# A change to a kernel

A Trainium2 kernel in raw Bass. Each change is traced through the code before it is run; then its result is given, and at the end why.

## The inputs

From the reference program:

~~~python
D_MODEL = 1024
BATCH = 1
SEQ = 256
DEPTH = 1
N_HEADS_A = 8
N_KV_HEADS_A = 2
HEAD_DIM_A = 64
IDX_HEADS = 8
IDX_DIM = 64
TOPK_MAX = 256
Q_BLOCK = 128
CONV_CH = 512
CONV_WIDTH = 31
N_MEM = 256
MEM_HEADS = 4
MEM_HEAD_DIM = 128
N_BRANCHES = 3
N_GROUPS = 4
EXPERTS_PER_GROUP = 8
N_EXPERTS = N_GROUPS * EXPERTS_PER_GROUP
TOP_K_INNER = 2
D_FF_EXPERT = 256
ROPE_THETA = 10000.0
EPS = 1e-6
SPLIT_SIZES = (
    N_HEADS_A * HEAD_DIM_A,
    N_KV_HEADS_A * HEAD_DIM_A,
    N_KV_HEADS_A * HEAD_DIM_A,
    IDX_HEADS * IDX_DIM,
    IDX_DIM,
    IDX_HEADS,
    2 * CONV_CH,
    MEM_HEADS * MEM_HEAD_DIM,
    N_BRANCHES * D_MODEL,
)
IN_COLS = sum(SPLIT_SIZES)
DEPTH_2 = 2
HEAD_DIM = 64
MIX_WIDTH = D_MODEL
ATT_Q_HEADS = (MIX_WIDTH // 2) // HEAD_DIM
ATT_KV_HEADS = 2
ATT_GROUP = ATT_Q_HEADS // ATT_KV_HEADS
ATT_WIDTH = ATT_Q_HEADS * HEAD_DIM
ATT_KV_WIDTH = ATT_KV_HEADS * HEAD_DIM
WINDOW = 128
BLOCK = 128
RWKV_HEADS = (MIX_WIDTH // 4) // HEAD_DIM
N_MOD = 9
def setup_inputs(seed=0):
    out = dict(first_inputs(seed))
    for name, value in second_inputs(seed + 1).items():
        if name != "x":
            out[name + "_2"] = value
    return out
def setup_inputs(seed=0):
    import zlib
    import numpy as np
    out = dict(_drawn_inputs(seed))
    spreads = {}
    factors = {'b_gate': 8.0,
     'ln_b': 4.933,
     'g_mem': 3.443,
     'g_qm': 8.0,
     'g_km': 3.572,
     'b_re': 8.0,
     'att_q_gain_2': 7.604,
     'att_k_gain_2': 7.569,
     'att_sinks_2': 12.271,
     'rwkv_w_w2_2': 8.0,
     'rwkv_a0_2': 3.63,
     'rwkv_a_w2_2': 4.054,
     'rwkv_k_k_2': 2.67,
     'rwkv_gn_w_2': 3.482,
     'rwkv_gn_b_2': 21.868}
    for name, (base, spread) in spreads.items():
        noise = np.random.default_rng([zlib.crc32(name.encode()), seed]).standard_normal(out[name].shape)
        drawn = base * np.exp(spread * noise) if base else spread * noise
        out[name] = __import__('jax').numpy.asarray(drawn.astype(out[name].dtype))
    for name, factor in factors.items():
        out[name] = (out[name] * factor).astype(out[name].dtype)
    return out
~~~

## The kernel

This version passes the check below. Parts that the changes do not touch are left out, as marked.

~~~python
import math
from contextlib import ExitStack
from dataclasses import dataclass
import numpy as np
import concourse.bass as bass
from concourse import mybir
P = 128
D = 1024
KD = D // P
T = 256
NT = T // P
EPS = 1e-6
# ... lines 13 to 19 left out
N_GROUP = 4
PER_GROUP = N_EXP // N_GROUP
TAPS = 31
LAYERS = 2
D_FF = 2816
CHUNK = 64
SLOTS = 6
SLAB = 2048
RING = 7
ADA_BLOCKS = 9 * D // P
KB = 256
# ... lines 31 to 34 left out
    ones = np.ones((P, P), np.float32)
    p = np.arange(P)
    half = (p[:, None] // 64 == p[None, :] // 64).astype(np.float32)
# ... lines 38 to 61 left out
    small = np.zeros((P, 8), np.float32)
# ... lines 63 to 65 left out
    parts = dict(eye=eye, ones=ones, small=small, half=half, rot=rot, dup0=dup0, dup1=dup1, cos=cos,
                 sin=sin, causal0=causal0, causal1=causal1, window1=window1, strict=strict, incl=incl,
                 reset=reset, before=(p[:, None] < p[None, :]).astype(np.float32),
                 iota=np.tile(p.astype(np.float32), (P, 1)), **{f"level{n}": v for n, v in enumerate(levels)})
# ... lines 70 to 73 left out
    return np.ascontiguousarray(np.concatenate(list(parts.values()), axis=1)), where
# ... lines 75 to 80 left out
SEMAPHORES = {
# ... lines 82 to 105 left out
    "uhi_ready": "the high part of half of a unit's up weights", "dhi_ready": "that of its down weights",
    "gt_hi": "a step's turned activations, high part (or whole, for a gathered tile)",
# ... lines 108 to 116 stand in the diff
    "qka_normed": "queries and key, normed", "rl_used": "rectified logits are used", "qa_roped": "queries, rotated",
    "ka_roped": "key, rotated", "dsa_mask": "the mask of selected keys", "qkm_normed": "memory queries and keys, normed",
# ... lines 119 to 154 left out
    for seg, members in enumerate(kinds):
        here, s0 = [], s
# ... lines 157 to 201 left out
def build(nc, a, out, dbg=None):
    F = mybir.dt.float32
# ... lines 204 to 209 left out
    with ctx:
        def sb(name, shape):
            return ctx.enter_context(nc.sbuf_tensor(name, shape, F))
        S = {name: ctx.enter_context(nc.semaphore(name)) for name in SEMAPHORES}
# ... lines 214 to 221 left out
        ada = sb("ada", [P, LAYERS * 72])
# ... lines 223 to 226 left out
        lora_g = sb("lora_g", [P, LAYERS, T])
        modg = sb("modg", [P, LAYERS * 6, KD])
# ... lines 229 to 234 stand in the diff
        rsB = sb("rsB", [P, 512])
        silu_at = nc.sbuf_base
        silu = sb("silu", [P, 2, T])
        gu = sb("gu", [P, 2, T])
# ... lines 239 to 245 stand in the diff
        region = sb("region", [P, region_n])
        bank = [ctx.enter_context(nc.psum_tensor(f"bank{i}", [P, 512], F)) for i in range(8)]
        def C(name, lo=0, hi=None):
            at, w = CW[name]
            return const[:, at + lo:at + (w if hi is None else hi)]
# ... lines 251 to 263 left out
        B1 = layout(0, memh=(8, T), qi=(4, T), ki=(T,), wi=(NT, 8), ka=(T,), kdup=(2, T), va=(NT, P), qa=(4, T),
                    u=(4, 30 + T), ug=(4, T), y=(4, T), qm=(4, T), km=(4, T), vm=(NT, 512),
                    gate=(24, T), oa=(4, T), amask=(NT, T), score=(NT, T), pick=(NT, T),
# ... lines 267 to 273 left out
        def parts_at(name, shape, offset):
            return nc.alloc_sbuf_tensor_at(name, [P, *shape], FR, offset=offset)
        def over(name, view, shape=(SLAB,)):
            return parts_at(name, shape, region_at + 4 * (view.offset - region[:, 0:1].offset))
        slab_low = [parts_at(f"slab_low{n}", [SLAB], slab_at + 4 * SLAB * n) for n in range(SLOTS)]
        def zone(at, n):
            return region[:, at:at + n]
        def split_zone(name, at, shape):
            return parts_at(name, shape, region_at + 4 * at)
        d_raw = [zone(8 * KB * x, SLAB) for x in range(2)]
# ... lines 284 to 289 stand in the diff
        perm = perm_r[:, :, :].bitcast(F)
        elog = zone(27 * KB, NT * N_EXP).rearrange("p (t e) -> p t e", t=NT)
        second = zone(27 * KB + NT * N_EXP, NT * PER_GROUP).rearrange("p (t e) -> p t e", t=NT)
        permT = zone(28 * KB, (N_GROUP - 1) * T).rearrange("p (i t) -> p i t", i=N_GROUP - 1)
# ... lines 294 to 300 stand in the diff
        gT_lo = [parts_at(f"gT_lo{b}", [2, T], silu_at + 4096 * b + 2048) for b in range(2)]
        gT_few = [nc.alloc_sbuf_tensor_at(f"gT_few{b}", [P, 2, P], F, offset=silu_at + 4096 * b)
                  for b in range(2)]
        act_s, gu_s = lnt[:, 0:T], lnt[:, T:2 * T]
        gu_f = [rsB[:, x * T:(x + 1) * T] for x in range(2)]
# ... lines 306 to 316 stand in the diff
        B2["C1T"] = flat_praw[:, 0:1024].rearrange("p (a b) -> p a b", a=2)
        B2["C2T"] = flat_praw[:, 1024:2048].rearrange("p (a b) -> p a b", a=2)
# ... lines 319 to 392 left out
        ring = []
        for_act, for_dve = [], []
        low_used = []
        up_slab = []
        UNITS, SLOTS_OF = plan()
# ... lines 398 to 405 left out
            return sum(1 for x in UNITS[:u + 1] if x.split)
# ... lines 407 to 413 stand in the diff
                [members[0].halves[0] + r + 2] if r > 2 else []
            return [x for x in h if chained or x <= members[-1].halves[1]]
# ... lines 416 to 418 left out
        GROUPS = [(t, h) for t in range(NT) for h in (0, 1, 4, 5)]
        MEM_GROUPS = [(t, h) for t in range(NT) for h in (0, 2)]
# ... lines 421 to 426 left out
        def _(pe):
            w = Seen()
            n_slab = [0]
            def mm(o, lhsT, rhs, start=False):
                return nc.tensor.matmul(o, lhsT, rhs, start=start, stop=True, skip_group_check=True)
            def product(consumer):
                n = len(ring)
                if n >= RING:
                    who, k = ring[n - RING]
                    if who:
                        pe.wait_ge(S["read_by_" + who], k)
                b = n % RING
                ring.append((consumer, sum(r == consumer for r, _ in ring) + 1))
                if consumer:
                    (for_act if consumer == "act" else for_dve).append(b)
                return bank[b]
# ... lines 443 to 447 left out
            def ring_free(b):
                who, k = next((r for n, r in reversed(list(enumerate(ring))) if n % RING == b), (None, 0))
                if who:
                    pe.wait_ge(S["read_by_" + who], k)
# ... lines 452 to 515 left out
            def keep_warm(n):
                ps = product(None)
                for _ in range(n):
                    mm(ps[:, 0:T], C("ones"), const[:, 0:T], True)
            def norm_sum(kc=KD):
                ps = product("act")
                for j in range(kc):
                    if j % 2 == 0:
                        pe.wait_ge(S["sq"], w("sq"))
                    m = mm(ps[:, 0:T], C("ones"), sq[:, j, :], j == 0)
                m.then_inc(S["for_act"], 1)
# ... lines 527 to 577 left out
            def up_mm(unit, t, s, kc):
# ... lines 579 to 582 left out
                hi = w_hi[h % 3][:, :].rearrange("p (k c) -> p k c", k=4)[:, k, :]
                lo = slab_low[up_slab[h][0]][:, :].rearrange("p (k c) -> p k c", k=4)[:, k, :]
                if unit.kind == "few":
                    cols = slice((unit.group - 1) * P, unit.group * P)
                    a_hi, a_lo = hg_hi[:, kc, cols], hg_lo[:, kc, cols]
                else:
                    cols = slice(t * P, (t + 1) * P)
# ... lines 590 to 594 left out
            def ffn_mm(unit, j, s, kc):
                h = unit.halves[j]
                if kc == 0:
                    pe.wait_ge(S["ulo_ready"], h + 1)
                hi = w_hi[h % 3][:, :].rearrange("p (k c) -> p k c", k=KD)[:, kc, :]
                lo = slab_low[up_slab[h][0]][:, :].rearrange("p (k c) -> p k c", k=KD)[:, kc, :]
                for ab in range(2):
                    o, cols = place(s)[:, ab * T:(ab + 1) * T], slice(ab * P, (ab + 1) * P)
                    mm(o, hi[:, cols], h_hi[:, kc, :], kc == 0 and ab == 0)
# ... lines 604 to 609 stand in the diff
                    n_slab[0] += 1
                    up_slab.append((slot, w(f"slab{slot}_in", 16)))
                    slab_end.append(half_used(h))
            def bank_free(s, seg):
# ... lines 614 to 617 left out
                if unit.kind == "ffn":
                    pe.wait_ge(S["gut"], old + 1)
# ... lines 620 to 735 left out
            def ffn(seg):
                quiet()
# ... lines 738 to 760 stand in the diff
                while len(ring) % RING:
                    ring.append((None, 0))
            pe.wait_ge(S["const_in"], w("const_in", 16))
            def to_features(src, sem):
                pe.wait_ge(S[sem], w(sem, 16))
                for kc in range(0, KD, 2):
# ... lines 767 to 770 left out
                    m.then_inc(S["for_act"], 1)
            def to_columns(n):
                ps = product("act")
                transpose(ps[:, 0:ROW_COUNTS[n]], rows[n][0:ROW_COUNTS[n], :]).then_inc(S["for_act"], 1)
# ... lines 775 to 937 left out
            for group in ((0, 1), (2,)):
# ... lines 939 to 942 left out
                m.then_inc(S["for_act"], 1)
# ... lines 944 to 950 left out
            m.then_inc(S["for_dve"], 1)
# ... lines 952 to 962 stand in the diff
                    key_value()
                    short = projection(hT, 4, "act")
# ... lines 965 to 970 left out
                    m.then_inc(S["for_act"], 1)
# ... lines 972 to 1135 left out
                    for b in range(KD):
# ... lines 1137 to 1142 left out
                                   j == 0)
# ... lines 1144 to 1151 stand in the diff
            for t in range(NT):
                for x in range(2):
# ... lines 1154 to 1157 left out
                    m.then_inc(S["for_act"], 1)
        @block.scalar
        def _(act):
# ... lines 1161 to 1164 left out
            def tables(name):
                if table[0] != name:
                    nc.scalar.preload_act_table_set(name)
                    table[0] = name
            LNEXP, SIG, SILU = "natural_log_exp_and_others", "sigmoid_and_others", "silu_and_others"
            def take():
                act.wait_ge(S["for_act"], w("for_act"))
                return bank[next(banks)]
# ... lines 1173 to 1175 left out
            def link(ins):
                ins.then_inc(S["act_step"], 1)
                act.wait_ge(S["act_step"], w("act_step"))
# ... lines 1179 to 1184 left out
            def rsqrt_of(ps_ap, dst, scale, bias, sem=None):
                n = ps_ap.shape[-1]
                if "rs" in w.n:
                    act.wait_ge(S["rs"], w.n["rs"])
                w("rs")
                ins = nc.scalar.activation(lnt[:, 0:n], ps_ap, ACT.Ln, scale=scale, bias=bias)
                read(ins)
                act.wait_ge(S["read_by_act"], w.n["read_by_act"])
                if "rs" in started:
                    act.wait_ge(S["rs_used"], w("rs_used"))
                started.add("rs")
                nc.scalar.activation(dst, lnt[:, 0:n], ACT.Exp, scale=-0.5).then_inc(S[sem], 1)
# ... lines 1197 to 1200 left out
            def norm(glu_next=False, parts=None, shift=None):
                tables(LNEXP)
                for x in range(0, KD, 2):
                    act.wait_ge(S["x_ready"], w("x_ready", 2))
                    nc.scalar.activation(sq[:, x:x + 2, :], xT[:, x:x + 2, :], ACT.Square).then_inc(S["sq"], 1)
                rsqrt_of(take()[:, 0:T], rsB[:, 0:T], 1.0 / D, C("small", 0, 1), "rs")
                if glu_next:
                    split_h(shift=shift)
                else:
                    split_h(parts)
                    split_slab(mix_hi, 2)
# ... lines 1212 to 1255 left out
            def up_high(h):
# ... lines 1257 to 1261 left out
                nc.scalar.activation(w_hi[h % 3][:, :], slab[slot][:, :], ACT.Copy).then_inc(S["uhi_ready"], 1)
            def down_high(unit):
# ... lines 1264 to 1266 left out
                if k >= 0:
                    act.wait_ge(S["down_done"], k + 1)
                nc.scalar.activation(d_hi[x][:, :], d_raw[b], ACT.Copy).then_inc(S["dhi_ready"], 1)
            low_slabs = iter(low_used)
            def split_slab(w_hi, k):
# ... lines 1272 to 1290 stand in the diff
                def turned_high(s):
# ... lines 1292 to 1294 left out
                    if unit.u >= 2:
                        act.wait_ge(S["down_done"], unit.u - 1)
                    src = place(s)[:, 0:T].rearrange("p (a b) -> p a b", a=2)
                    dst = gT_hi[b][:, :, t * P:(t + 1) * P] if unit.split else gT_few[b][:, :, :]
                    nc.scalar.activation(dst, src, ACT.Copy).then_inc(S["gt_hi"], 1)
                def copy_y(i):
                    act.wait_ge(S["down_done"], next(u.u for u in members if u.group == i and u.x == 7) + 1)
                    if i > 1:
                        act.wait_ge(S["scattered"], i - 1)
# ... lines 1304 to 1308 left out
                for unit, t, s, pending in SLOTS_OF[0]:
# ... lines 1310 to 1323 left out
                    if s == 0:
                        act.wait_ge(S["c_in"], 16)
                        nc.scalar.activation(c_act, c_act, ACT.Silu).then_inc(S["c_act"], 1)
                up_high(members[-1].halves[1] + 3)
                copy_y(N_GROUP - 1)
            def ffn(seg, chained):
                tables(SILU)
                members = [u for u in UNITS if u.seg == seg]
                s0, h0 = members[0].steps[0], members[0].halves[0]
                def hidden_high(s):
                    unit = unit_of(s)
                    b, j = unit.u % 2, s - unit.steps[0]
# ... lines 1336 to 1346 stand in the diff
                        up_high(h)
# ... lines 1348 to 1432 left out
            def gate(c):
                evac(B1["gate"][:, c, :], func=ACT.Sigmoid, bias=col("b_gate", c))
# ... lines 1435 to 1478 left out
            for t in range(NT):
                m = nc.scalar.activation(route("e21", t, 1), route("e8", t, 8)[:, 1:2], ACT.Exp,
                                         bias=route("nv1", t, 1))
# ... lines 1482 to 1490 left out
            evac(permT[:, 2, :])
# ... lines 1492 to 1499 stand in the diff
                    split_slab(mix_hi, k)
# ... lines 1501 to 1585 left out
                nc.scalar.activation(sq[:, 0:2, :], V["W"], ACT.Square).then_inc(S["yc_sq"], 1)
                rsqrt_of(take()[:, 0:512], rsB[:, 0:512], 1.0 / 64, C("small", 1, 2), "rs")
                act.wait_ge(S["mix_ready"], l + 1)
# ... lines 1589 to 1595 stand in the diff
                    evac(hT[:, 4 * t + 2 * x:4 * t + 2 * x + 2, :].rearrange("p a b -> p (a b)"), 512)
            act.wait_ge(S["read_by_act"], w.n["read_by_act"])
# ... lines 1598 to 1602 left out
        def _(dve):
# ... lines 1604 to 1606 left out
            def take():
                dve.wait_ge(S["for_dve"], w("for_dve"))
                return bank[next(banks)]
# ... lines 1610 to 1612 left out
            def step(ins):
                ins.then_inc(S["dve_step"], 1)
                w("dve_step")
            def later(k=0):
                dve.wait_ge(S["dve_step"], w.n["dve_step"] - k)
            def link(ins):
                step(ins)
                later()
            def norm(src, gain, dst, sem="hn", bias=None, split=False, hi=h_hi, lo=h_lo):
                dve.wait_ge(S["rs"], w("rs"))
                for j in range(KD + 3):
                    if j < KD:
                        ins = V_.scalar_tensor_tensor(dst[:, j, :], src[:, j, :], gain(j), rsB[:, 0:T],
                                                      ALU.mult, ALU.mult)
                        if bias is None:
                            ins.then_inc(S[sem], 1)
                        else:
                            step(ins)
                    if bias is not None and 1 <= j <= KD:
                        later(1 if j < KD else 0)
                        V_.tensor_scalar(dst[:, j - 1, :], dst[:, j - 1, :], bias(j - 1), None, ALU.add)\
                            .then_inc(S[sem], 1)
                    if j == KD:
                        dve.wait_ge(S[sem], w(sem, KD))
                        dve.sem_inc(S["rs_used"], 1)
                    if split and j >= 3:
                        dve.wait_ge(S["h_high"], w("h_high"))
                        V_.tensor_tensor(lo[:, j - 3, :], hT[:, j - 3, :], hi[:, j - 3, :].bitcast(F),
                                         ALU.subtract).then_inc(S["h_split"], 1)
            def router_low(first, end):
                for j in range(first, end):
# ... lines 1644 to 1661 stand in the diff
                slot = up_slab[h][0]
                dve.wait_ge(S["uhi_ready"], h + 1)
                V_.tensor_tensor(slab_low[slot][:, :], slab[slot][:, :], w_hi[h % 3][:, :].bitcast(F), ALU.subtract)\
                    .then_inc(S["ulo_ready"], 1)
# ... lines 1666 to 1670 left out
            def scale_rs(dst, gain_col, nb):
                dve.wait_ge(S["rs"], w("rs"))
# ... lines 1673 to 1720 left out
            def attend(groups, *args, **kw):
                scaled, probabilities = attention(groups, *args, **kw)
# ... lines 1723 to 1732 left out
            def ada_piece(seg, p):
                l, c0, _, rate = ADA_PLAN[seg]
                o, r = 72 * l + c0 + p, p % (2 * rate)
                part = (ffn_ada if seg else moe_ada)[r]
# ... lines 1737 to 1743 stand in the diff
                    else:
                        dve.wait_ge(S[name], k)
                    if gate is None:
# ... lines 1747 to 1756 stand in the diff
                def hidden(s):
                    unit = unit_of(s)
                    t = s - unit.steps[0]
                    dve.wait_ge(S["silu_ready"], s + 1)
                    if s:
                        dve.wait_ge(S["tr_done"], s)
                    c = route("cfull", t, 8)[:, unit.x:unit.x + 1] if unit.kind == "full" else \
                        cg[:, (unit.group - 1) * 8 + unit.x:(unit.group - 1) * 8 + unit.x + 1]
                    V_.scalar_tensor_tensor(gu_s, act_s, c, place(s)[:, T:2 * T], ALU.mult, ALU.mult)\
                        .then_inc(S["gut"], 1)
                def turned_low(s):
# ... lines 1768 to 1772 left out
                    cols = slice(t * P, (t + 1) * P)
# ... lines 1774 to 1784 left out
                for unit, t, s, pending in SLOTS_OF[0]:
                    use = ada_slot(0, s)
                    if s == 1:
                        dve.wait_ge(S["c_act"], w("c_act"))
# ... lines 1789 to 1798 left out
                    if unit is not None and s == unit.steps[-1]:
                        up_low(unit.halves[1] + 2)
# ... lines 1801 to 1808 stand in the diff
                def hidden(s):
                    dve.wait_ge(S["silu_ready"], s + 1)
# ... lines 1811 to 1816 stand in the diff
                    dve.wait_ge(S["gt_hi"], s + 1)
                    V_.tensor_tensor(gT_lo[b][:, j, :], gu_f[s % 2], gT_hi[b][:, j, :].bitcast(F), ALU.subtract)\
                        .then_inc(S["gt_lo"], 1)
                for unit, j, s, pending in SLOTS_OF[seg]:
                    r = s - s0
# ... lines 1822 to 1828 stand in the diff
                        up_low(h)
# ... lines 1830 to 1838 left out
                        ada_piece(seg, p)
# ... lines 1840 to 1846 stand in the diff
                dve.wait_ge(S["ada_step"], ada_before(1 + 2 * l if 0 in parts else 2 + 2 * l))
                made = slice(at + lo, at + lo + n)
                link(V_.tensor_tensor(ada[:, made], ada[:, made], b_ada[:, made], ALU.add))
                for s in parts:
                    tile, ga, _ = par_at(("g_ffn1_2", "g_mix_2", "g_ffn2_2")[s], l)
                    link(V_.scalar_tensor_tensor(modg[:, l * 6 + s, :],
                                                 ada[:, at + (3 * s + 1) * 8:at + (3 * s + 2) * 8],
                                                 1.0, tile[:, ga:ga + 8], ALU.add, ALU.mult))
                    f = 1.0 if s == 1 else 0.5
# ... lines 1856 to 1861 stand in the diff
            norm(memT, lambda j: col("g_mem", j), B1["memh"], "memh")
# ... lines 1863 to 1948 left out
            both = [(own, g) for g in range(len(GROUPS))] + [(mem, g) for g in range(len(MEM_GROUPS))]
# ... lines 1950 to 1957 left out
                    merge(1 if i <= len(GROUPS) else 0, d)
# ... lines 1959 to 1965 stand in the diff
                        read(V_.tensor_tensor(xT[:, d, :], xT[:, d, :], ps[:, 0:T], ALU.add))
                    else:
# ... lines 1968 to 1973 stand in the diff
                step(V_.memset(route2(nm, n), PAD))
# ... lines 1975 to 2064 left out
            for l in range(LAYERS):
                V = B2
                gain = lambda s, l=l: (lambda j: modg[:, l * 6 + s, j:j + 1])
                shift = lambda s, l=l: (lambda j: ada[:, 72 * l + 3 * s * 8 + j:72 * l + 3 * s * 8 + j + 1])
# ... lines 2069 to 2076 stand in the diff
                for k in range(2, MIX_SLABS):
                    mix_low(l, k)
# ... lines 2079 to 2083 left out
                link(V_.tensor_tensor(V["ysh"], V["praw"][:, :, 0:T], V["praw"][:, :, 1:1 + T], ALU.subtract))
# ... lines 2085 to 2096 left out
                    step(V_.tensor_tensor_scan(V["cs"][:, c, :], C("reset"), V["sw"][:, c, :], 0.0, ALU.mult, ALU.add))
# ... lines 2098 to 2104 left out
                    step(V_.tensor_scalar(V["ysh"][:, 2 + c, :], V["aa"][:, c, :], 1.0, col("rwkv_k_a_2", c, l),
                                          ALU.subtract, ALU.mult))
                later()
                link(V_.scalar_tensor_tensor(k_, V["ysh"][:, 2:4, :], 1.0, k_, ALU.add, ALU.mult))
                for c in range(2):
                    step(V_.scalar_tensor_tensor(V["ysh"][:, c, :], r_[:, c, :], col("rwkv_r_k_2", c, l),
                                                 k_[:, c, :], ALU.mult, ALU.mult))
# ... lines 2112 to 2142 left out
                            link(V_.tensor_tensor(off, V["AT"][:, g, :].rearrange("p (a b) -> p a b", a=4),
                                                  b3(C("level0"), 4), ALU.mult))
                            link(V_.tensor_tensor(TT, b3(C("eye"), 4), off, ALU.subtract))
                            dve.sem_inc(S["tt_ready"], 1)
                            link(V_.tensor_tensor(off, V["AT"][:, g, :].rearrange("p (a b) -> p a b", a=4),
                                                  b3(C("level1"), 4), ALU.mult))
# ... lines 2149 to 2157 left out
                            read(V_.tensor_tensor(V["Tm"][:, g, :], V["Tm"][:, g, :], ps[:, :], ALU.subtract))
                        ps = take()
                        read(V_.tensor_tensor(V["TT"][:, g, :], V["TT"][:, g, :], ps[:, :], ALU.subtract))
                        if lev < 5:
                            link(V_.tensor_tensor(V["off"][:, g, :].rearrange("p (a b) -> p a b", a=4),
                                                  V["AT"][:, g, :].rearrange("p (a b) -> p a b", a=4),
                                                  b3(C(f"level{lev + 1}"), 4), ALU.mult))
# ... lines 2165 to 2207 left out
                dve.wait_ge(S["rs"], w("rs"))
# ... lines 2209 to 2218 left out
                dve.sem_inc(S["mix_ready"], 1)
# ... lines 2220 to 2227 stand in the diff
        @block.sync
        def _(sp):
            w = Seen()
            n_slab = [0]
            def before(n):
                if n >= SLOTS:
                    name, k = slab_end[n - SLOTS]
                    sp.wait_ge(S[name], k)
# ... lines 2236 to 2256 left out
            def stream(members, source, gate_sem=None):
# ... lines 2258 to 2262 left out
                for n, unit in enumerate(members):
                    up_load(unit, source(unit, "up"))
                    if n == 1 and gate_sem:
                        sp.wait_ge(S[gate_sem], w(gate_sem))
# ... lines 2267 to 2270 left out
            def ada_loads(unit):
# ... lines 2272 to 2275 left out
                s0, before_ = first.steps[0], ada_before(unit.seg)
                for r in range(UNITS[unit.u - 1].steps[0] - s0 + 1, unit.steps[0] - s0 + 1):
# ... lines 2278 to 2283 stand in the diff
                            sp.wait_ge(S["ada_step"], before_ + p - 2 * rate + 1)
                        elif before_:
                            sp.wait_ge(S["ada_step"], before_)
# ... lines 2287 to 2289 left out
                        sp.dma_start((moe_ada if unit.seg == 0 else ffn_ada)[x], src).then_inc(S[f"ada_in{x}"], 16)
            first_c = CW["half"][0]
            sp.dma_start(const[:, 0:first_c], a["const"][:, 0:first_c]).then_inc(S["const_in"], 16)
            sp.dma_start(xin, a["x"][0].rearrange("(t p) d -> p t d", p=P)).then_inc(S["x_in"], 16)
            w_in = a["w_in"][0]
            matrix(w_in, 768, 512)
            sp.dma_start(memin, a["mem"][0].rearrange("(t p) d -> p t d", p=P)).then_inc(S["mem_in"], 16)
# ... lines 2297 to 2384 left out
~~~

## The check

Each version is built for the chip and then run in the instruction-level simulator with its race detector on. The run must end, and the outputs must be finite and agree with the reference within bounds. A version can fail by a data race, a semaphore race, a deadlock, NaN or inf, wrong values, a read of memory that it has not written, or a refusal by the build. The simulator fills memory that was never written with NaN and refuses most reads of bytes that still belong to an earlier tile. The race detector takes semaphore waits and drains, with what follows from them, as order. Queue order serves between TensorE's matmuls and transposes, except in the row-tile case below; on another engine it does not order a compute instruction's write after an earlier compute instruction's read, whatever the distance. It also counts as data races, when nothing orders them, two engines on one PSUM bank and 32-partition quadrant, reads included; two matmuls from different row tiles of one tiling mode into one bank and quadrant; and two Pool instructions in which different Q7 cores both read or both write the same 16 partitions, the cores being counted from each operand's start partition. A wait on an engine's compute instruction covers its earlier compute instructions. Most reads of SBUF or PSUM bytes last written under another tensor's name are refused, padding included.

## Change 1, to the kernel above

~~~diff
--- before.py
+++ after.py
@@ -108,9 +108,12 @@
     "hg_high": "the high part of a chunk of the gathered h", "y_copied": "half of a group's output, on chip",
     "tok_ready": "h by tokens",
     "h_high": "the high part of a chunk of the normalised residual",
+    "raw_high": "the high part of a shift, or of a chunk of the scaled residual", "raw_sq": "two chunks of its squares",
     "ulo_ready": "the low part of half of a unit's up weights", "dlo_ready": "that of its down weights",
     "gt_lo": "a step's turned activations, low part", "hg_low": "a chunk of the gathered h, low part",
     "h_split": "both parts of a chunk of the normalised residual",
+    "raw_split": "both parts of a shift, or of a chunk of the scaled residual", "mod_ready": "a part's gain and shift",
+    "sq_sum": "its squares, added to two chunks", "raw_gate": "the gate half of a step of the scaled residual, normalised",
     "dve_step": "a step of its own chains", "hn": "a chunk of the normalised residual",
     "memh": "a chunk of the normalised memory", "memh_all": "all of it, its source is free",
     "rs_used": "the reciprocal norms are used", "ki_normed": "index key, normed", "idx_roped": "index queries and key",
@@ -229,6 +232,7 @@
         xT = sb("xT", [P, KD, T])
         hT_at = nc.sbuf_base
         hT = sb("hT", [P, KD, T])
+        sb("hT_more", [P, 2 * KD])
         sq_at = nc.sbuf_base
         sq = sb("sq", [P, KD, T])
         lnt = sb("lnt", [P, 512])
@@ -239,7 +243,7 @@
         rows = [silu[:, 0, 0:P]] + [gu[:, n // 2, (n % 2) * P:(n % 2 + 1) * P] for n in range(4)] \
             + [silu[:, 1, 0:P]]
         gT_more = sb("gT_more", [P, 4 * T])
-        tiny = sb("tiny", [P, 192])
+        tiny = sb("tiny", [P, 184])
         ids = ctx.enter_context(nc.sbuf_tensor("ids", [1, 8], mybir.dt.int32))
         region_n = 25616
         region_at = (nc.sbuf_base + 31) // 32 * 32
@@ -284,6 +288,7 @@
         d_low = [split_zone(f"d_low{x}", 8 * KB * x, [SLAB]) for x in range(2)]
         d_hi = [split_zone(f"d_hi{x}", (16 + 8 * x) * KB, [SLAB]) for x in range(2)]
         w_hi = [split_zone(f"w_hi{x}", (32 + 8 * x) * KB, [SLAB]) for x in range(3)]
+        raw_hi, raw_lo = split_zone("raw_hi", 88 * KB, [KD, T + 2]), parts_at("raw_lo", [KD, T + 2], hT_at)
         h_hi, h_lo = split_zone("h_hi", 56 * KB, [KD, T]), split_zone("h_lo", 64 * KB, [KD, T])
         GS = (N_GROUP - 1) * P
         perm_r = split_zone("perm_r", 24 * KB, [NT, GS])
@@ -294,7 +299,7 @@
         hg_hi, hg_lo = split_zone("hg_hi", 72 * KB, [KD, GS]), split_zone("hg_lo", 84 * KB, [KD, GS])
         htok_hi, htok_lo = parts_at("htok_hi", [NT, D], sq_at), split_zone("htok_lo", 16 * KB, [NT, D])
         y_few = sq[:, 4:8, :].rearrange("p a b -> p (a b)")
-        c_act = zone(96 * KB, D)
+        c_act = zone(96 * KB + 2 * KD, D)
         moe_ada = [hT[:, 4 * x:4 * x + 4, :].rearrange("p a b -> p (a b)") for x in range(2)]
         ffn_ada = [zone((72 + 4 * x) * KB, D) for x in range(4)]
         gT_hi = [parts_at(f"gT_hi{b}", [2, T], silu_at + 4096 * b) for b in range(2)]
@@ -306,11 +311,12 @@
         B2 = layout(0, q=(4, T), k=(T,), kdup=(2, T), v=(NT, P), praw=(8, 1 + T),
                     pm=(8, T), W=(2, T), gB=(2, T), sw=(2, T), csp=(2, T), Winv=(2, T), Wprev=(2, T), aa=(2, T),
                     kk=(2, T), al=(2, T), be=(2, T), kap=(2, T), rho=(2, T), bon=(2, T),
-                    ysh=(8, T), AT=(2, 512), BT=(2, 512), Tm=(2, 512), TT=(2, 512), off=(2, 512),
+                    AT=(2, 512), BT=(2, 512), Tm=(2, 512), TT=(2, 512), off=(2, 512),
                     M1=(2, 512), R=(T,), state=(2, P), cb=(2, T), cc=(2, T), ch=(2, T), cu=(2, 2 + T),
-                    cs=(2, T))
+                    cs=(2, T), ysh=(8, T))
+        assert B2["cs"].offset + 2 * T <= region[:, 88 * KB:].offset
         B2["o"], B2["cy"] = B2["q"], B2["ch"]
-        assert B2["cs"].offset + 2 * T <= c_act.offset
+        assert B2["ysh"].offset + KD * T <= c_act.offset
         for n, name in enumerate(("vt", "bt", "kt", "negU")):
             B2[name] = B2["ysh"][:, 2 * n:2 * n + 2, :]
         flat_praw = B2["praw"].rearrange("p a b -> p (a b)")
@@ -407,7 +413,16 @@
         def unit_of(s):
             return next(u for u in UNITS if s in u.steps)
         def place(s):
-            return bank[s % (2 if unit_of(s).seg == 0 else 4)]
+            seg = unit_of(s).seg
+            if seg and s == SLOTS_OF[seg][0][2] + 2:
+                return bank[4]
+            return bank[s % (2 if seg == 0 else 4)]
+        def raw_place(s0, x, ab):
+            return bank[(s0 + ((0, 3), (1, 2))[x][ab]) % 4][:, 0:T + 2]
+        def twice(v):
+            return v.unsqueeze(2).to_broadcast([P, KD, 2])
+        def shift_col(x, ab):
+            return tiny[:, 152 + 2 * x + ab:153 + 2 * x + ab]
         def next_halves(seg, r, chained):
             members = [u for u in UNITS if u.seg == seg]
             h = [members[0].halves[0] + 3, members[0].halves[0] + 4] if r == 2 else \
@@ -604,6 +619,25 @@
                     mm(o, hi[:, cols], h_lo[:, kc, :])
                     m = mm(o, lo[:, cols], h_hi[:, kc, :])
                 return m
+            def raw_mm(unit, x, s0, kc):
+                h = unit.halves[x]
+                if kc == 0:
+                    pe.wait_ge(S["ulo_ready"], h + 1)
+                hi = w_hi[h % 3][:, :].rearrange("p (k c) -> p k c", k=KD)[:, kc, :]
+                lo = slab_low[up_slab[h][0]][:, :].rearrange("p (k c) -> p k c", k=KD)[:, kc, :]
+                for ab in range(2):
+                    o, cols = raw_place(s0, x, ab), slice(ab * P, (ab + 1) * P)
+                    mm(o, hi[:, cols], raw_hi[:, kc, :], kc == 0)
+                    mm(o, hi[:, cols], raw_lo[:, kc, :])
+                    m = mm(o, lo[:, cols], raw_hi[:, kc, :])
+                return m
+            def raw_norm_sum(seg):
+                while len(ring) % RING != 6:
+                    ring.append((None, 0))
+                ps = product("act")
+                pe.wait_ge(S["sq_sum"], seg)
+                mm(ps[:, 0:T], C("ones"), sq[:, 0, :], True)
+                mm(ps[:, 0:T], C("ones"), sq[:, 1, :]).then_inc(S["for_act"], 1)
             def slabs_of(unit):
                 for h in unit.halves:
                     slot = n_slab[0] % SLOTS
@@ -738,23 +772,35 @@
                 members = [u for u in UNITS if u.seg == seg]
                 s0 = members[0].steps[0]
                 w("hn", KD)
-                for unit, j, s, pending in SLOTS_OF[seg][:-1]:
+                slabs_of(members[0])
+                pe.wait_ge(S["raw_split"], w("raw_split"))
+                for kc in range(KD // 2):
+                    pe.wait_ge(S["raw_split"], w("raw_split"))
+                    for x in range(2):
+                        raw_mm(members[0], x, s0, kc)
+                for x in range(2):
+                    for kc in range(KD // 2, KD):
+                        if x == 0:
+                            pe.wait_ge(S["raw_split"], w("raw_split"))
+                        m = raw_mm(members[0], x, s0, kc)
+                    m.then_inc(S["up_done"], 1)
+                    if x == 0:
+                        raw_norm_sum(seg)
+                for unit, j, s, pending in SLOTS_OF[seg][2:-1]:
                     if j == 0:
                         slabs_of(unit)
-                    if s == s0:
-                        for kc in range(KD):
-                            pe.wait_ge(S["h_split"], w("h_split"))
-                            for x in range(2):
-                                m = ffn_mm(unit, x, s + x, kc)
-                                if kc == KD - 1:
-                                    m.then_inc(S["up_done"], 1)
-                    if s <= s0 + 1:
-                        continue
+                    if s == s0 + 3:
+                        pe.wait_ge(S["gut"], s0 + 1)
                     bank_free(s, seg)
                     for kc in range(KD):
+                        if s == s0 + 2:
+                            pe.wait_ge(S["h_split"], w("h_split"))
                         m = ffn_mm(unit, j, s, kc)
                         if kc == KD - 1:
                             m.then_inc(S["up_done"], 1)
+                    if s == s0 + 3:
+                        pe.wait_ge(S["gut"], s0 + 3)
+                        ring_free(6)
                     if j:
                         down(UNITS[unit.u - 1])
                 down(members[-1])
@@ -952,11 +998,11 @@
             moe()
             for l in range(LAYERS):
                 for part in range(2):
-                    norm_sum()
-                    keep_warm(6)
                     if part == 0:
                         ffn(1 + 2 * l)
                         continue
+                    norm_sum()
+                    keep_warm(6)
                     V = B2
                     w("hn", KD)
                     project_split(range(12), mix_hi, m_hi, m_lo, paced=True)
@@ -1144,8 +1190,6 @@
                         m.then_inc(S["for_dve"], 1)
                         if b % 2:
                             used("for_dve")
-                norm_sum()
-                keep_warm(6)
                 ffn(2 + 2 * l)
             for i in range(KD):
                 pe.wait_ge(S["x_ready_pe"], w("x_ready_pe"))
@@ -1272,19 +1316,31 @@
                 slot, there = next(low_slabs)
                 act.wait_ge(S[f"slab{slot}_in"], there)
                 nc.scalar.activation(w_hi[k % 3][:, :], slab[slot][:, :], ACT.Copy).then_inc(S["phi_ready"], 1)
-            def split_h(h_hi=h_hi, shift=None):
+            def split_h(h_hi=h_hi, shift=None, src=hT):
                 for j in range(KD):
                     act.wait_ge(S["hn"], w("hn"))
                     if shift is None:
                         ins = nc.scalar.activation(h_hi[:, j, :], hT[:, j, :], ACT.Copy)
                     else:
-                        ins = nc.scalar.activation(h_hi[:, j, :], hT[:, j, :], ACT.Identity, bias=shift(j))
+                        ins = nc.scalar.activation(h_hi[:, j, :], src[:, j, :], ACT.Identity, bias=shift(j))
                     ins.then_inc(S["h_high"], 1)
             def silu_of(s):
                 act.wait_ge(S["up_done"], s + 1)
                 if s:
                     act.wait_ge(S["gut"], s)
                 nc.scalar.activation(act_s, place(s)[:, 0:T], ACT.Silu).then_inc(S["silu_ready"], 1)
+            def raw_norm(seg, gain, shift):
+                tables(LNEXP)
+                act.wait_ge(S["mod_ready"], seg)
+                nc.scalar.activation(raw_hi[:, :, T:T + 2], twice(shift), ACT.Copy).then_inc(S["raw_high"], 1)
+                for d in range(KD):
+                    act.wait_ge(S["x_ready"], w("x_ready"))
+                    nc.scalar.activation(raw_hi[:, d, 0:T], xT[:, d, :], ACT.Copy, scale=gain[:, d:d + 1])\
+                        .then_inc(S["raw_high"], 1)
+                for x in range(0, KD, 2):
+                    nc.scalar.activation(sq[:, x:x + 2, :], xT[:, x:x + 2, :], ACT.Square).then_inc(S["raw_sq"], 1)
+                rsqrt_of(take()[:, 0:T], rsB[:, T:2 * T], 1.0 / D, C("small", 0, 1), "rs")
+                split_h(shift=lambda j: shift[:, j:j + 1], src=sq)
             def moe():
                 tables(SILU)
                 members = [u for u in UNITS if u.seg == 0]
@@ -1336,11 +1392,14 @@
                     act.wait_ge(S["gut"], s + 1)
                     act.wait_ge(S["down_done"], unit.u - 1)
                     nc.scalar.activation(gT_hi[b][:, j, :], gu_f[s % 2], ACT.Copy).then_inc(S["gt_hi"], 1)
+                def raw_silu(x):
+                    act.wait_ge(S["raw_gate"], w("raw_gate"))
+                    nc.scalar.activation(act_s, act_s, ACT.Silu, bias=shift_col(x, 0)).then_inc(S["silu_ready"], 1)
                 for unit, j, s, pending in SLOTS_OF[seg]:
                     r = s - s0
                     ahead = next_halves(seg, r, chained)
                     for x in pending:
-                        silu_of(x)
+                        raw_silu(x - s0) if x < s0 + 2 else silu_of(x)
                     if unit is None:
                         tables(LNEXP)
                     for h in ahead[:1]:
@@ -1492,8 +1551,7 @@
             moe()
             for l in range(LAYERS):
                 V = B2
-                shift = lambda s, l=l: (lambda j: ada[:, 72 * l + 3 * s * 8 + j:72 * l + 3 * s * 8 + j + 1])
-                norm(glu_next=True, shift=shift(0))
+                raw_norm(1 + 2 * l, modg[:, l * 6, :], ada[:, 72 * l:72 * l + 8])
                 ffn(1 + 2 * l, False)
                 act.wait_ge(S["ada_step"], ada_before(2 + 2 * l))
                 for k in range(2):
@@ -1589,7 +1647,7 @@
                 first = next(u for u in UNITS if u.seg == 2 + 2 * l)
                 for h in range(first.halves[0], first.halves[0] + 3):
                     up_high(h)
-                norm(glu_next=True, shift=shift(2))
+                raw_norm(2 + 2 * l, modg[:, l * 6 + 2, :], ada[:, 72 * l + 48:72 * l + 56])
                 ffn(2 + 2 * l, l < LAYERS - 1)
             for t in range(NT):
                 for x in range(2):
@@ -1644,18 +1702,32 @@
                     dve.wait_ge(S["h_high"], w("h_high"))
                     V_.tensor_tensor(h_lo[:, j, :], hT[:, j, :], h_hi[:, j, :].bitcast(F), ALU.subtract)\
                         .then_inc(S["h_split"], 1)
+            def raw_shift(shift):
+                dve.wait_ge(S["raw_high"], w("raw_high"))
+                V_.tensor_tensor(raw_lo[:, :, T:T + 2], twice(shift), raw_hi[:, :, T:T + 2].bitcast(F),
+                                 ALU.subtract).then_inc(S["raw_split"], 1)
+            def raw_low(d, gain):
+                dve.wait_ge(S["raw_high"], w("raw_high"))
+                V_.scalar_tensor_tensor(raw_lo[:, d, 0:T], xT[:, d, :], gain[:, d:d + 1],
+                                        raw_hi[:, d, 0:T].bitcast(F), ALU.mult, ALU.subtract)\
+                    .then_inc(S["raw_split"], 1)
+            def raw_squares():
+                dve.wait_ge(S["raw_sq"], w("raw_sq", KD // 2))
+                link(V_.tensor_tensor(sq[:, 0:4, :], sq[:, 0:4, :], sq[:, 4:8, :], ALU.add))
+                V_.tensor_tensor(sq[:, 0:2, :], sq[:, 0:2, :], sq[:, 2:4, :], ALU.add).then_inc(S["sq_sum"], 1)
             def norm_dense(gain, shift):
+                rs = rsB[:, T:2 * T]
                 dve.wait_ge(S["rs"], w("rs"))
                 for j in range(KD + 2):
                     if j < KD:
-                        V_.scalar_tensor_tensor(hT[:, j, :], xT[:, j, :], gain(j), rsB[:, 0:T], ALU.mult, ALU.mult)\
+                        V_.scalar_tensor_tensor(sq[:, j, :], xT[:, j, :], gain[:, j:j + 1], rs, ALU.mult, ALU.mult)\
                             .then_inc(S["hn"], 1)
                     if j == KD:
                         dve.wait_ge(S["hn"], w("hn", KD))
                         dve.sem_inc(S["rs_used"], 1)
                     if j >= 2:
                         dve.wait_ge(S["h_high"], w("h_high"))
-                        V_.scalar_tensor_tensor(h_lo[:, j - 2, :], hT[:, j - 2, :], shift(j - 2),
+                        V_.scalar_tensor_tensor(h_lo[:, j - 2, :], sq[:, j - 2, :], shift[:, j - 2:j - 1],
                                                 h_hi[:, j - 2, :].bitcast(F), ALU.add, ALU.subtract)\
                             .then_inc(S["h_split"], 1)
             def up_low(h):
@@ -1737,7 +1809,7 @@
                 dve.wait_ge(S[f"ada_in{r}"], w(f"ada_in{r}", 16))
                 V_.scalar_tensor_tensor(part, part, 1.0, c_act, ALU.mult, ALU.mult, accum_out=ada[:, o:o + 1])\
                     .then_inc(S["ada_step"], 1)
-            def add_output(seg, gate, name, k):
+            def add_output(seg, gate, name, k, gain=None):
                 for x in range(4):
                     if x < 3:
                         dve.wait_ge(S["bank_done"], 3 * seg + x + 1)
@@ -1747,10 +1819,15 @@
                         V_.tensor_tensor(xT[:, 2 * x:2 * x + 2, :], xT[:, 2 * x:2 * x + 2, :],
                                          bank[4 + x][:, :].rearrange("p (a b) -> p a b", a=2), ALU.add)\
                             .then_inc(S["x_ready"], 2)
-                        continue
-                    for d in (2 * x, 2 * x + 1):
+                    for d in (2 * x, 2 * x + 1) if gate is not None else ():
                         V_.scalar_tensor_tensor(xT[:, d, :], bank[4 + x][:, (d % 2) * T:(d % 2 + 1) * T], gate(d),
                                                 xT[:, d, :], ALU.mult, ALU.add).then_inc(S["x_ready"], 1)
+                    if gain is not None and x:
+                        raw_low(2 * x - 2, gain)
+                        raw_low(2 * x - 1, gain)
+                if gain is not None:
+                    raw_low(KD - 2, gain)
+                    raw_low(KD - 1, gain)
                 dve.wait_ge(S["x_ready"], w("x_ready", KD))
             def moe():
                 members = [u for u in UNITS if u.seg == 0]
@@ -1801,8 +1878,11 @@
                     for p in use:
                         ada_piece(0, p)
                 up_low(members[-1].halves[1] + 3)
+                modulation(0, (0,))
+                raw_shift(ada[:, 0:8])
                 copy_y(N_GROUP - 1)
-                add_output(0, None, "scattered", N_GROUP - 1)
+                add_output(0, None, "scattered", N_GROUP - 1, modg[:, 0, :])
+                raw_squares()
             def ffn(seg, gate, chained, mixer=None):
                 members = [u for u in UNITS if u.seg == seg]
                 s0 = members[0].steps[0]
@@ -1811,6 +1891,19 @@
                     if s - 2 >= s0:
                         dve.wait_ge(S["gt_lo"], low_steps(s - 2))
                     V_.tensor_tensor(gu_f[s % 2], act_s, place(s)[:, T:2 * T], ALU.mult).then_inc(S["gut"], 1)
+                def raw_hidden(s):
+                    x, rs = s - s0, rsB[:, T:2 * T]
+                    dve.wait_ge(S["up_done"], s + 1)
+                    if x:
+                        dve.wait_ge(S["gut"], s)
+                    for ab in range(2):
+                        step(V_.tensor_copy(shift_col(x, ab), raw_place(s0, x, ab)[:, T:T + 1]))
+                    later()
+                    V_.tensor_tensor(act_s, raw_place(s0, x, 0)[:, 0:T], rs, ALU.mult).then_inc(S["raw_gate"], 1)
+                    link(V_.tensor_tensor(gu_s, raw_place(s0, x, 1)[:, 0:T], rs, ALU.mult))
+                    dve.wait_ge(S["silu_ready"], s + 1)
+                    V_.scalar_tensor_tensor(gu_f[x], gu_s, shift_col(x, 1), act_s, ALU.add, ALU.mult)\
+                        .then_inc(S["gut"], 1)
                 def hidden_low(s):
                     unit = unit_of(s)
                     b, j = unit.u % 2, s - unit.steps[0]
@@ -1822,7 +1915,7 @@
                     use = ada_slot(seg, r)
                     ahead = next_halves(seg, r, chained)
                     for x in pending:
-                        hidden(x)
+                        raw_hidden(x) if x < s0 + 2 else hidden(x)
                     for p in use[:1]:
                         ada_piece(seg, p)
                     for h in ahead[:1]:
@@ -1840,7 +1933,14 @@
                 if mixer is not None:
                     for k in range(2):
                         mix_low(mixer, k)
-                add_output(seg, gate, "down_done", members[-1].u + 1)
+                l = seg // 2
+                if seg % 2 or l == LAYERS:
+                    add_output(seg, gate, "down_done", members[-1].u + 1)
+                    return
+                modulation(l, (0,))
+                raw_shift(ada[:, 72 * l:72 * l + 8])
+                add_output(seg, gate, "down_done", members[-1].u + 1, modg[:, l * 6, :])
+                raw_squares()
             def modulation(l, parts):
                 at = 72 * l
                 _, lo, n, _ = ADA_PLAN[2 * l + (0 not in parts)]
@@ -1856,6 +1956,7 @@
                     link(V_.tensor_scalar(modg[:, l * 6 + 3 + s, :],
                                           ada[:, at + (3 * s + 2) * 8:at + (3 * s + 3) * 8],
                                           1.0, f, ALU.add, ALU.mult))
+                dve.sem_inc(S["mod_ready"], 1)
             dve.wait_ge(S["params"], w("params"))
             link(V_.memset(B1["u"][:, :, 0:30], 0.0))
             norm(xT, lambda j: col("g_mix", j), hT)
@@ -1959,7 +2060,7 @@
             for d in range(KD):
                 merge(2, d)
             dve.sem_inc(S["merged"], 1)
-            def residual(gate):
+            def residual(gate, gain=None):
                 for d in range(KD):
                     ps = take()
                     if gate is None:
@@ -1968,6 +2069,10 @@
                         read(V_.scalar_tensor_tensor(xT[:, d, :], ps[:, 0:T], gate(d), xT[:, d, :],
                                                      ALU.mult, ALU.add))
                     dve.sem_inc(S["x_ready"], 1)
+                    if gain is not None and d:
+                        raw_low(d - 1, gain)
+                if gain is not None:
+                    raw_low(KD - 1, gain)
                 w("x_ready", KD)
             residual(None)
             for nm, n in (("gpad", 16), ("list1", 8), ("list2", 8)):
@@ -2069,8 +2174,7 @@
                 gate = lambda s, l=l: (lambda j: modg[:, l * 6 + 3 + s, j:j + 1])
                 def flat(nm):
                     return V[nm].rearrange("p a b -> p (a b)")
-                modulation(l, (0,))
-                norm_dense(gain(0), shift(0))
+                norm_dense(modg[:, l * 6, :], ada[:, 72 * l:72 * l + 8])
                 ffn(1 + 2 * l, gate(0), False, l)
                 modulation(l, (1, 2))
                 norm(xT, gain(1), hT, bias=shift(1), split=True, hi=m_hi, lo=m_lo)
@@ -2220,8 +2324,10 @@
                 first = next(u for u in UNITS if u.seg == 2 + 2 * l)
                 for h in range(first.halves[0], first.halves[0] + 3):
                     up_low(h)
-                residual(gate(1))
-                norm_dense(gain(2), shift(2))
+                raw_shift(ada[:, 72 * l + 48:72 * l + 56])
+                residual(gate(1), modg[:, l * 6 + 2, :])
+                raw_squares()
+                norm_dense(modg[:, l * 6 + 2, :], ada[:, 72 * l + 48:72 * l + 56])
                 ffn(2 + 2 * l, gate(2), l < LAYERS - 1)
             for i in range(KD):
                 dve.sem_inc(S["x_ready_pe"], 1)
@@ -2278,6 +2384,8 @@
                     for p in ada_slot(unit.seg, r):
                         if p == 0 and unit.seg == 0:
                             sp.wait_ge(S["tok_ready"], w("tok_ready"))
+                        if p == 0 and unit.seg == 2:
+                            sp.wait_ge(S["sq_sum"], unit.seg)
                         if p == 0 and unit.seg == 1:
                             sp.wait_ge(S["up_done"], s0)
                         if p >= 2 * rate:
~~~

### Trace

1. Hunks in order.
- Semaphores added: raw_high, raw_sq, raw_split, mod_ready, sq_sum, raw_gate.
- SBUF: `hT_more` (16 floats) placed after `hT`; `tiny` cut from 192 to 184; `raw_hi` at 88 KB of the region, `raw_lo` at `hT_at`; `c_act` moved up by 16 floats.
- B2: `ysh` moved last.
- PSUM: `place` sends step s0+2 to bank 4; `raw_place` spreads two steps over banks 0-3; `shift_col` lies in tiny 152-155.
- PE: `raw_mm`, `raw_norm_sum` (bank 6), a rebuilt start of `ffn`; norm_sum and keep_warm removed before `ffn`.
- ACT: `split_h(src=)`, `raw_norm`, `raw_silu`.
- DVE: `raw_shift`, `raw_low`, `raw_squares`, `norm_dense` into sq, `add_output` and `residual` with gain, `raw_hidden`, modulation moved earlier.
- SP: seg 2 waits sq_sum before its first ada load.

2. Do the sizes fit? `raw_lo` holds 8·258 = 2064 floats; hT plus hT_more is 2048+16 = 2064. `raw_hi` runs 22528 to 24592, and c_act starts at 24576+16 = 24592 and ends at 25616 = `region_n`. The arena grows by 16−8 = 8 floats, 32 bytes; the full total cannot be formed. Users of tiny past 184 are left out.

3. B2 by the printed shapes, if packed: `bon` ends at 12808, AT starts there, M1 ends at 18952, cb 19464, cc 19976, ch 20488, cu 21000, cs 21516 to 22028, ysh 22028 to 24076. Both asserts hold (22028 ≤ 22528, 24076 ≤ 24592). New overlap: ch, which is also `cy`, and cs now lie under `ffn_ada` (18432 to 22528). Could a seg 2 ada load overwrite cy while PE still reads it? SP now waits `sq_sum` ≥ 2 at p == 0, which DVE raises after `residual` has taken all eight products; later p follow on the SP queue. That closes it. The places of `mix_hi`, `m_hi` and `m_lo` against the moved names are left out.

4. Is `raw_hi` written over live `hg_lo` (21504 to 24576) at the end of moe? ACT's `copy_y(N_GROUP - 1)` waits down_done of the last few unit, so PE's up products are finished. `raw_lo` over `moe_ada`: `modulation(0, (0,))` first waits ada_step for every piece. For seg 2, ysh lies under raw_hi; its use ends before the mixer output that ACT awaits with mix_ready, though the last reads are left out.

5. Counts. raw_high: 1 shift + 8 chunks by ACT; DVE takes 1 in `raw_shift`, 8 in `raw_low`. raw_split: 9 raised; PE waits once, then four, then four with x == 0. mod_ready: moe gives 1, `modulation(0,(1,2))` 2, the end of seg 2 gives 3, `modulation(1,(1,2))` 4, matching raw_norm's seg 1 to 4. sq_sum runs 1 to 4 likewise. x_ready: eight single waits per raw_norm against eight increments, by two in moe. Every byte of raw_hi and raw_lo is written under its own name before PE reads it.

6. Can the new waits form a cycle? At the end of moe DVE stops in `raw_shift` before its own copy_y. ACT must reach raw_norm; its last copy_y waits down_done and scattered 2, both already served by earlier work. In `add_output`, raw_low(0) waits on ACT, which needs only x_ready from x = 0. In seg 2, ACT does three up_high, then raw_norm; DVE does three up_low, then raw_shift. PE reaches raw_norm_sum needing sq_sum, which needs raw_sq, which needs only x_ready. ACT's take follows raw_sq. SP's new wait comes in the ada loads of a unit after the first; ACT needs halves of the first two units. The interleaving inside `stream` is partly left out, but `residual` depends on no ada load of seg 2.

7. PSUM, with s0 = 40 (group 0: 8 units by 2 steps; three few groups by 8). Raw x=0 uses banks 0 and 3, x=1 banks 1 and 2. Step 42 goes to bank 4. Step 43 uses bank 3, and PE waits gut 41, when DVE has finished raw step 40. Steps 44, 45 and 46 reuse banks 0, 1, 2; `gut` old+1 with old = s−4 gives 41, 42, 43, enough for each, though old is set in an unseen line. Bank 4 becomes a down bank in the first `down`, at step 43: PE first waits `gut` s0+3, when DVE has finished step 42, and `ring_free(6)`, when ACT's Ln has read the norm. Before step 42 writes bank 4, `h_split` places it after add_output's read of that bank.

8. Does gut s0+3 stall for ever? Step 42's product is issued before it, and ACT and DVE process it without down of unit 0; up_high of h0+5 waits for half h0+2, beside any wait in its left-out lines. hidden_high asks down_done unit.u−1, met for the first two units. No cycle appears.

9. In seg 2, by raw_split alone, raw_mm could start while `residual` still reads later products from ring banks. PE passes raw_split after raw_low(0), with d ≥ 2 perhaps unread in banks 0-3. `quiet()` stands first in ffn and should hold PE until ring readers finish, but its body is left out. The PSUM page reports that two engines on one bank and quadrant are an error, so this rests on quiet.

10. rsB: rs sits in rsB[T:2T], also `gu_f[1]`. raw_hidden(x=1) writes gu_f[1] after `link` on the gu_s product, which covers both reads of rs. norm_dense reads rs earlier and waits hn for all eight. x=0 writes gu_f[0], not rs. Parity: raw uses gu_f[x], the rest gu_f[s % 2]; s0 = 40, 62, 84, 106 are even (11 units of 2), so they agree.

11. lnt: DVE writes act_s after `rs`, hence after ACT's Exp read lnt. For x=1 it waits gut s, so its earlier read of act_s and gu_s is finished. The shift columns are waited for by `later()` before raw_gate, so ACT's bias and DVE's scalar are fresh; the VectorE page warns that a scalar which the next op reads with no wait is stale.

12. sq: y_few lies there, but the squares follow all x_ready, whose last pair follows scattered 3. norm_dense overwrites sq[0:2] after rs, hence after PE's two ones products. The ring is padded to 6, then one entry makes it a multiple of 7; bank 6 was read by add_output before sq_sum.

13. Values: W·(gain·x)·rs + W·shift, the shift carried in column T, equals the old W·(gain·x·rs + shift). Hi/lo parts are formed from the same product. N = 258 fits a bank. Each DVE operation takes one PSUM tensor. Silu's table is loaded in ffn after the LNEXP work.

14. Nothing printed leads to a failure. The riskiest accesses are PE's early raw products in seg 2, held by `quiet()`, and step s0+2 in bank 4, closed by `pe.wait_ge(S["gut"], s0 + 3)`. Remaining doubt: the moved B2 names against unseen mixer zones, which would show as a data race. The forecast is a pass.

Verdict before the run: it passes the check (chance of passing: 73 in 100).

### Result

The version passed the check. It also gave the right result on a Trainium2 chip.

## Why change 1 passed

A near version failed with a data race:

~~~text
RaceCondition: Single-core race (core 0)
WRITE(region) without proper synchronization with prior op READ(region) which is PE instruction #4854, but this WRITE is only synchronized with PE instructions through #4847. The current op is SDMA packets on HWDGE queue of SP (qSPDynamicHW) engines 0,1,2,3,4,5,6,7,8,9,10,11,12,13,14,15 (#267 on engine 0).
Prior Instruction I-5755 :  PE Matmult out=[dt.float32@bank6_set:[[512, 128], [1, 256]]] in=[dt.float32@region_set+20488:[[25616, 128], [1, 256]], dt.float32@slab4_set+1536:[[2048, 128], [1, 128]]] start_tensor_calc=False stop_tensor_calc=True tile_size=(128, 128) tile_position=(0, 0) 
[cut]
~~~

From that version to this one:

~~~diff
--- before.py
+++ after.py
@@ -2385,4 +2385,6 @@
                         if p == 0 and unit.seg == 0:
                             sp.wait_ge(S["tok_ready"], w("tok_ready"))
+                        if p == 0 and unit.seg == 2:
+                            sp.wait_ge(S["sq_sum"], unit.seg)
                         if p == 0 and unit.seg == 1:
                             sp.wait_ge(S["up_done"], s0)
~~~

The easiest place to break is the layout hunk, which moves `ysh` to the end of `B2`. Each name from `AT` to `cs` drops by 2048 floats, so `ch`, also `B2["cy"]`, goes from 22536 to 20488. `ffn_ada` covers 18432 to 22528, and its tile x = 2 covers 20480 to 21504, so a block for segment 2's modulation now lands on `cy`.

The near version lacks only this wait:
`if p == 0 and unit.seg == 2:`
`sp.wait_ge(S["sq_sum"], unit.seg)`

Its message names a PE read of `region_set+20488`, exactly where `cy` starts, 256 floats wide, and a later write by SP's DMA queue, ordered with PE only through #4847 while the read is #4854. The written address is not printed; likely it is `ffn_ada[2]`.

The wait holds because DVE raises `sq_sum` to 2 in `raw_squares()`, after `residual(gate(1), ...)` has done `take()` for all eight mixer products. Each take waits on the PE, and by the check's rule such a wait covers earlier PE instructions. Later loads follow the p == 0 wait in SP's program order. For the first four loads of segment 2 the older `ada_step` wait orders DVE's use of these tiles, not PE's read of `cy`. Before the move, `cy` began 8 floats past `ffn_ada`'s end, which protected it there.

The trace in hindsight. The forecast was right. Step 3 decided it: it placed `ch` at 20488, the address in the message, and closed it with the `sq_sum` wait. One false count there: "New overlap: ch, which is also `cy`, and cs". `cu`, 21000 to 21516, also newly lies under `ffn_ada`; it stood at 23048 before. So do the first 500 floats of `ysh`, 22028 to 22528, which stood at 12808 before; step 3 names neither.

Step 14 ranked the early raw products and bank 4 as riskiest, though the near run shows the `cy` overlap was the place that needed a new line.

Steps resting on left-out lines: 2 (users of `tiny`, the full total), 3 (mixer zones), 4 (last reads of `ysh`), 6 (`stream`), 7 (`old`, s0 = 40), 8 (`up_high`), 9 (`quiet`). The pass settles for the simulator that none of these gives a race or a hang; the chip result was also right.

To carry over. When a layout change moves a buffer's offset, recompute every shifted name against the zones that DMA loads fill, and check that the loading queue waits for the last reader of each name newly under them.
